# A change to a kernel

A Trainium2 kernel in raw Bass. Each change is traced through the code before it is run; then its result is given, and at the end why.

## The inputs

From the reference program:

~~~python
D_MODEL = 2048
BATCH = 1
SEQ = 256
DEPTH = 1
DEC_BATCH = 8
DEC_SEQ = 8
PAST_LEN = 1024
PAGE_SIZE = 128
N_HEADS = 16
QK_NOPE = 128
QK_ROPE = 64
QK_DIM = QK_NOPE + QK_ROPE
V_DIM = 128
KV_LORA = 512
ROPE_BASE = 10000.0
ATTN_SCALE = QK_DIM ** -0.5
Q_BLOCK = 128
POOL_WINDOWS = (2, 4, 8, 16)
N_POOL_GROUPS = len(POOL_WINDOWS)
POOL_WIDTH = D_MODEL // 2
POOL_GROUP = POOL_WIDTH // N_POOL_GROUPS
POOL_BUF = max(POOL_WINDOWS) - 1
D_FF = 5632
CONV_W = 3
EPS = 1e-6
Q_COLS = N_HEADS * QK_DIM
N_BRANCHES = 2
SPLITS = (Q_COLS, Q_COLS + KV_LORA, Q_COLS + KV_LORA + QK_ROPE, Q_COLS + KV_LORA + QK_ROPE + POOL_WIDTH)
IN_WIDTH = SPLITS[-1] + N_BRANCHES * D_MODEL
kernel_name = 'mla_pool_gated_hybrid_step'
_drawn_inputs = setup_inputs
def setup_inputs(seed: int = 0) -> dict:
    key = jax.random.key(seed)
    ks = jax.random.split(key, 32)
    f32 = jnp.float32
    def nrm(k, shape, scale):
        return jax.random.normal(k, shape, f32) * scale
    n_pages = PAST_LEN // PAGE_SIZE
    n_used = DEC_BATCH * n_pages
    n_phys = (n_used * 5) // 4
    page_table = jax.random.permutation(ks[0], n_phys)[:n_used].reshape(DEC_BATCH, n_pages).astype(jnp.int32)
    L = DEPTH
    return {
        'x_prompt': nrm(ks[1], (BATCH, SEQ, D_MODEL), 1.0),
        'x_sample': nrm(ks[2], (DEC_BATCH, DEC_SEQ, D_MODEL), 1.0),
        'cache_kv_latent': nrm(ks[3], (L, n_phys, PAGE_SIZE, KV_LORA), 1.0),
        'cache_k_rope': nrm(ks[4], (L, n_phys, PAGE_SIZE, QK_ROPE), 1.0),
        'page_table': page_table,
        'state_pool': nrm(ks[5], (L, DEC_BATCH, POOL_BUF, POOL_WIDTH), 1.0),
        'state_conv': nrm(ks[6], (L, DEC_BATCH, CONV_W - 1, D_FF), 1.0),
        'norm_attn_g': 1.0 + nrm(ks[7], (L, D_MODEL), 0.02),
        'w_in': nrm(ks[8], (L, D_MODEL, IN_WIDTH), D_MODEL ** -0.5),
        'b_gates': nrm(ks[9], (L, N_BRANCHES, D_MODEL), 0.02),
        'kv_norm_g': 1.0 + nrm(ks[10], (L, KV_LORA), 0.02),
        'w_uk': nrm(ks[11], (L, KV_LORA, N_HEADS, QK_NOPE), KV_LORA ** -0.5),
        'w_uv': nrm(ks[12], (L, KV_LORA, N_HEADS, V_DIM), KV_LORA ** -0.5),
        'w_attn_out': nrm(ks[13], (L, N_HEADS * V_DIM, D_MODEL), (N_HEADS * V_DIM) ** -0.5),
        'w_pool_group': nrm(ks[14], (L, N_POOL_GROUPS, POOL_GROUP, POOL_GROUP), POOL_GROUP ** -0.5),
        'pool_scale': 1.0 + nrm(ks[15], (L, POOL_WIDTH), 0.02),
        'w_pool_out': nrm(ks[16], (L, POOL_WIDTH, D_MODEL), POOL_WIDTH ** -0.5),
        'w_o': nrm(ks[17], (L, D_MODEL, D_MODEL), D_MODEL ** -0.5),
        'norm_ffn_g': 1.0 + nrm(ks[18], (L, D_MODEL), 0.02),
        'w_up': nrm(ks[19], (L, D_MODEL, 2 * D_FF), D_MODEL ** -0.5),
        'conv_w': nrm(ks[20], (L, CONV_W, D_FF), CONV_W ** -0.5),
        'conv_b': nrm(ks[21], (L, D_FF), 0.02),
        'w_down': nrm(ks[22], (L, D_FF, D_MODEL), D_FF ** -0.5),
        'norm_final_g': 1.0 + nrm(ks[23], (D_MODEL,), 0.02),
    }
def setup_inputs(seed=0):
    import zlib
    import numpy as np
    out = dict(_drawn_inputs(seed))
    spreads = {}
    factors = {'cache_k_rope': 3.878,
     'norm_attn_g': 2.82,
     'b_gates': 8.0,
     'kv_norm_g': 7.349,
     'pool_scale': 6.017,
     'norm_ffn_g': 8.12,
     'conv_b': 20.312,
     'norm_final_g': 23.846}
    for name, (base, spread) in spreads.items():
        noise = np.random.default_rng([zlib.crc32(name.encode()), seed]).standard_normal(out[name].shape)
        drawn = base * np.exp(spread * noise) if base else spread * noise
        out[name] = __import__('jax').numpy.asarray(drawn.astype(out[name].dtype))
    for name, factor in factors.items():
        out[name] = (out[name] * factor).astype(out[name].dtype)
    return out
~~~

## The kernel

This version passes the check below. Parts that the changes do not touch are left out, as marked.

~~~python
from contextlib import ExitStack
import concourse.bass as bass
from concourse import mybir
F32 = mybir.dt.float32
F32R = mybir.dt.float32r
I32 = mybir.dt.int32
ACT = mybir.ActivationFunctionType
ALU = mybir.AluOpType
AX = mybir.AxisListType
P = 128
D, NP, NB, NT = 2048, 256, 8, 8
NS = NB * NT
T = NP + NS
KD = D // P
H, DN, DR, DV, R = 16, 128, 64, 128, 512
RT = R // P
PAST, PAGE = 1024, 128
NPG = PAST // PAGE
PW, BUF = 1024, 15
PT_ = PW // P
FF, CW = 5632, 3
FT = FF // P
SCALE = float(DN + DR) ** -0.5
EPS = 1e-6
NEG = -1e30
SLAB = 16 * P
PSEG, SSEG = BUF + NP, BUF + NT
PEXT = PSEG + NB * SSEG
CPS, CSS = CW - 1 + NP, CW - 1 + NT
CEXT = CPS + NB * CSS
FPC = 4
NCH = FT // FPC
ORDER = [("ckv", 4), ("pool", 8), ("q_rope", 8), ("krope_group", 2), ("gate_b", 16), ("pool_out", 8),
# ... lines 34 to 36 left out
NSLAB = 0
# ... lines 38 to 40 left out
GS = G0["sample"]
NDENSE = NSLAB - 2 * NB
QUAD = NPG // 2
TCOL = R + DR
def dense_index(g):
    return g if g < GS else g - 2 * NB
def split_index(g):
    return g - (4 if g > G0["ukt"] else 0) - (4 if g > G0["uv2"] else 0)
def raw_index(g):
    return dense_index(g) - (2 if g >= G0["ukt"] + 4 else 0) - (2 if g >= G0["uv2"] + 4 else 0)
NWHOLE = G0["ffn"] - split_index(G0["ffn"])
VEC = {}
NVEC = 0
# ... lines 54 to 57 left out
CST = {}
NCST = 0
# ... lines 60 to 63 left out
def program(nc, slabs, x, vecs, consts, cache_t, cache, pages, pool_hist, conv_hist,
# ... lines 65 to 67 left out
    def region(nbytes):
        at = place[0]
        place[0] += nbytes + (-nbytes) % 64
        assert place[0] <= nc.sbuf_usable_end, place
        return at
    def sb(name, shape, dt=F32, at=None):
        n = 4
        for d in shape[1:]:
            n *= d
        return nc.alloc_sbuf_tensor_at(name, shape, dt, offset=region(n) if at is None else at)
    with ExitStack() as ctx:
        def sem(name):
            return ctx.enter_context(nc.semaphore(name))
# ... lines 81 to 99 left out
        TB = KD * T * 4
# ... lines 101 to 104 left out
        ol_reg = region(TB)
        ch_reg = region(2 * RT * T * 4)
        qr_reg = region(8 * T * 4)
        left = region(4096)
        c_raw = [sb("c_raw0", [P, QUAD * R], at=ch_reg), sb("c_raw1", [P, QUAD * R])]
        gate_a = sb("gate_a", [P, KD, T], at=a_reg)
        m_hi = sb("m_hi", [P, KD, T], F32R, at=a_reg)
        op_hi = sb("op_hi", [P, PT_, T], F32R, at=a_reg)
        op_lo = sb("op_lo", [P, PT_, T], F32R, at=a_reg + TB // 2)
        gate_b = sb("gate_b", [P, KD, T], at=b_reg)
        m_lo = sb("m_lo", [P, KD, T], F32R, at=b_reg)
        uext = sb("uext", [P, PT_, PEXT], at=b_reg)
        hist = sb("hist", [P, PT_ * NB, BUF], at=b_reg + PT_ * PEXT * 4)
        pstate = sb("pstate", [P, PT_, 1 + NB, BUF], at=b_reg + PT_ * PEXT * 4)
        h_hi = sb("h_hi", [P, KD, T], F32R, at=r1)
        h_lo = sb("h_lo", [P, KD, T], F32R, at=r1 + TB)
        kT = sb("kT", [P, H, NP], at=r1)
        vv = sb("vv", [P, 2, H * DV], at=r1 + 16384)
        sm = sb("sm", [P, 3, 3 * P], at=r1 + 32768)
        pt = sb("pt", [P, 2, 3 * P], at=r1 + 32768 + 4608)
        qlat = sb("qlat", [P, NB, RT, P], at=r1)
        ola = sb("ola", [P, NB, RT, P], at=r1)
        cnew = sb("cnew", [NT, NB, R], at=r1 + 16384)
        ql_hi = sb("ql_hi", [P, 2, R], F32R, at=r1 + 32768)
        ql_lo = sb("ql_lo", [P, 2, R], F32R, at=r1 + 32768 + 4096)
        xT = sb("xT", [P, KD, T], at=qn_reg)
        ta = sb("pool_ta", [P, 2, PEXT], at=qn_reg)
        tb = sb("pool_tb", [P, 2, PEXT], at=qn_reg + 4096)
        pl = sb("pooled", [P, 2, 2, T], at=qn_reg + 8192)
        op32 = sb("op32", [P, 2, T], at=qn_reg + 14336)
        qn = sb("qn", [P, H, T], at=qn_reg)
        o_hi = sb("o_hi", [P, H, T], F32R, at=qn_reg)
        x1 = sb("x1", [P, KD, T], at=qn_reg)
        sq = sb("sq", [P, KD, T], at=ol_reg)
        p_hi = sb("p_hi", [P, PT_, T], F32R, at=ol_reg)
        p_lo = sb("p_lo", [P, PT_, T], F32R, at=ol_reg + TB // 2)
        o_lo = sb("o_lo", [P, H, T], F32R, at=ol_reg)
        x_again = sb("x_again", [P, KD, T], at=ol_reg)
        c32 = sb("c32", [P, RT, T])
        kr = sb("kr", [P, T])
        c_hi = sb("c_hi", [P, RT, T], F32R, at=ch_reg)
        c_lo = sb("c_lo", [P, RT, T], F32R, at=ch_reg + RT * T * 4)
        m32 = sb("m32", [P, 2, T], at=ch_reg)
        mt = sb("m_tmp", [P, 2, T], at=ch_reg + 4096)
        qr = sb("qr", [P, 8, T], at=qr_reg)
        sp_ = sb("s_probs", [P, PAST + NT], at=qr_reg)
        spt = sb("spt", [P, PAST], at=qr_reg + 4160)
        sptn = sb("s_ptn", [NT, P], at=qr_reg + 4160 + 4096)
        qsw = sb("q_swap", [P, 2, T], at=left)
        qr_s = sb("qr_s", [DR, NB, NT, H], at=left)
        h2_hi = sb("h2_hi", [P, KD, T], F32R, at=r1)
        h2_lo = sb("h2_lo", [P, KD, T], F32R, at=r1 + TB)
        hid_hi = sb("hid_hi", [P, FPC, T], F32R, at=a_reg)
        hid_lo = sb("hid_lo", [P, FPC, T], F32R, at=a_reg + FPC * T * 4)
        aext = sb("aext", [P, 2, CEXT], at=a_reg + 2 * FPC * T * 4)
        cv = sb("cv", [P, 3, CEXT], at=a_reg + 13312)
        silu = sb("silu", [P, 2, CEXT], at=b_reg)
        hid32 = sb("hid32", [P, 2, T], at=b_reg + 4096)
        chist = sb("chist", [P, FT, NB, CW - 1], at=b_reg + 8192)
        cstate = sb("cstate", [P, FT, 1 + NB, CW - 1], at=b_reg + 12288)
        ps = ctx.enter_context(nc.psum_tensor("ps", [P, 8, 512], F32))
        def col(name, i):
            return vec[:, VEC[name] + i:VEC[name] + i + 1]
        def const(name, n=None):
            return cst[:, CST[name]:CST[name] + n]
        ident, ones = const("ident", P), const("ones", P)
        x_in = [sem(f"x_in{i}") for i in range(4)]
        vec_in, hist_in, again_in, chist_in = (sem(n) for n in ("vec_in", "hist_in", "again_in", "chist_in"))
        acc_step = [sem(f"acc_step{i}") for i in range(4)]
        raw_full = [sem("raw_full0"), sem("raw_full1")]
        hi_ready, lo_ready = sem("hi_ready"), sem("lo_ready")
        slab_used, slab_taken = sem("slab_used"), sem("slab_taken")
        sq_done, sum_done, norm, h_32, h_hi_r, h_lo_r = ([sem(f"{n}{i}") for i in range(4)] for n in
                                                         ("sq_done", "sum_done", "norm", "h_32", "h_hi_r", "h_lo_r"))
        u_zero, u_hist, st_done = sem("u_zero"), sem("u_hist"), sem("st_done")
        pool_step, pooled_r, pool_hi, pool_lo = (sem(n) for n in ("pool_step", "pooled_r", "pool_hi", "pool_lo"))
        op_32, op_hi_r, op_lo_r = sem("op_32"), sem("op_hi_r"), sem("op_lo_r")
        kr_copied, kr_step, kr_ready = sem("kr_copied"), sem("kr_step"), sem("kr_ready")
        qr_copied, qr_step, qr_ready = sem("qr_copied"), sem("qr_step"), sem("qr_ready")
        sc_done, sc_masked, mx_done, ex_done, rc_done, pn_done, pt_done, pt_taken, pv_done, ohi_done, olo_done = (
            sem("p_" + n) for n in ("sc_done", "sc_masked", "mx_done", "ex_done", "rc_done", "pn_done", "pt_done",
                                    "pt_taken", "pv_done", "ohi_done", "olo_done"))
        qrs_ready, cn_done, cn_taken = sem("qrs_ready"), sem("cn_done"), sem("cn_taken")
        t_full = [sem("t_full0"), sem("t_full1")]
        c_full, c_used = [sem("c_full0"), sem("c_full1")], sem("c_used")
        (ss_done, sn_done, sx_step, sx_done, sr_step, spn_done, spt_done, spt_act, spt_dve, spv_done, sl_done,
         ql_hi_r, ql_lo_r) = (
            sem("s_" + n) for n in ("ss_done", "sn_done", "sx_step", "sx_done", "sr_step", "spn_done", "spt_done",
                                    "spt_act", "spt_dve", "spv_done", "sl_done", "ql_hi_r", "ql_lo_r"))
        om_hi = sem("om_hi")
        whole_full = [sem("whole_full0"), sem("whole_full1")]
        mg_step, mg_32, mg_hi, mg_lo = sem("mg_step"), sem("mg_32"), sem("mg_hi"), sem("mg_lo")
        ah_ready, a_ready, cv_step, silu_r, hd_32, hd_hi, hd_lo = (
            sem("f_" + n) for n in ("ah_ready", "a_ready", "cv_step", "silu_r", "hd_32",
                                    "hd_hi", "hd_lo"))
        a_zero, cs_done, dn_done, dn_taken = sem("f_a_zero"), sem("f_cs_done"), sem("f_dn_done"), sem("f_dn_taken")
        y_step, out_sem = sem("y_step"), sem("out_sem")
        def page_halves(w, q):
            return (w[q][:, :].rearrange("p (a c) -> p a c", a=QUAD),
                    t_raw[q][:, :].rearrange("p (a c) -> p a c", a=QUAD)[:, :, 0:R])
        block = ctx.enter_context(nc.Block())
        @block.sync
        def _(sp):
            for c in range(4):
                sp.dma_start(xT[:, 4 * c:4 * c + 4, :], x[:, 4 * c:4 * c + 4, :]).then_inc(x_in[c], 16)
            sp.dma_start(raw[0], slabs[0]).then_inc(raw_full[0], 16)
            sp.dma_start(vec[:, :], vecs).then_inc(vec_in, 16)
            sp.dma_start(cst[:, :], consts).then_inc(vec_in, 16)
            sp.dma_start(page_sb[:, :], pages).then_inc(vec_in, 16)
            sp.dma_start(raw[1], slabs[1]).then_inc(raw_full[1], 16)
            sp.dma_start(hist[:, :, :], pool_hist).then_inc(hist_in, 16)
            def stream(g0, g1):
                d0 = dense_index(g0)
                with sp.Fori(d0 // 2, (d0 + g1 - g0) // 2) as i:
                    for s in range(2):
                        sp.wait_ge(lo_ready, i * 2 + (split_index(g0) - d0 + s - 1))
                        sp.dma_start(raw[s], slabs[i * 2 + s]).then_inc(raw_full[s], 16)
            stream(2, G0["ukt"])
            def pages_of(b, q):
                first = b * NPG + q * QUAD
                return nc.values_load_multi_w_load_instructions(
                    page_sb[0:1, first:first + QUAD], engines=(mybir.EngineType.SP,), min_val=0, max_val=n_phys - 1)[1]
            def whole_slabs(name, free):
                for q in range(2):
                    sp.wait_ge(slab_used, free + q + 1)
                    sp.dma_start(whole[2 + q], slabs[dense_index(G0[name] + 2 + q)]).then_inc(whole_full[q], 16)
            def into_raw(g):
                sp.dma_start(raw[g % 2], slabs[dense_index(g)]).then_inc(raw_full[g % 2], 16)
            def by_latent(b, q):
                pages4 = pages_of(b, q)
                for j in range(QUAD):
                    sp.dma_start(t_raw[q][:, j * TCOL:(j + 1) * TCOL],
                                 cache_t[bass.ds(pages4[j], 1)].rearrange("a p c -> (a p) c")).then_inc(t_full[q], 16)
            def by_token(b, q):
                if b:
                    sp.wait_ge(c_used, 2 * (b - 1) + q + 1)
                else:
                    sp.wait_ge(slab_used, G0["ukt"])
                pages4 = pages_of(b, q)
                for j in range(QUAD):
                    sp.dma_start(c_raw[q][:, j * R:(j + 1) * R],
                                 cache[bass.ds(pages4[j], 1)].rearrange("a p c -> (a p) c")).then_inc(c_full[q], 16)
# ... lines 247 to 263 left out
                if i == NB - 1:
                    whole_slabs("uv2", G0["uv2"] - 2)
                if i >= 1:
                    for q in range(2):
                        by_token(i, q)
            for q in range(2):
                sp.wait_ge(slab_used, G0["uv2"] + q + 1)
                into_raw(G0["attn_out"] + q)
            stream(G0["attn_out"] + 2, NSLAB)
            sp.wait_ge(cs_done, 2 * FT)
            sp.dma_start(conv_out, cstate[:, :, :, :]).then_inc(out_sem, 16)
            for k in range(4):
                sp.wait_ge(y_step, 4 * (k + 1))
                sp.dma_start(y[:, 4 * k:4 * k + 4, :], x1[:, 4 * k:4 * k + 4, :]).then_inc(out_sem, 16)
            sp.wait_ge(st_done, 16)
            sp.wait_ge(out_sem, 16 * 7)
        @block.gpsimd
        def _(pool):
            def halves_lo(n, lo, src, hi):
                for k in range(KD):
                    pool.wait_ge(h_hi_r[n], k + 1)
                    nc.gpsimd.tensor_tensor(lo[:, k, :], src[:, k, :], hi[:, k, :], ALU.subtract).then_inc(h_lo_r[n], 1)
            halves_lo(0, h_lo, xT, h_hi)
            pool.wait_ge(hist_in, 16)
            sample = uext[:, :, PSEG:].rearrange("p a (b t) -> p a b t", b=NB)
            hv = hist[:, :, :].rearrange("p (a b) t -> p a b t", a=PT_)
            nc.gpsimd.memset(uext[:, :, 0:BUF], 0.0).then_inc(u_zero, 1)
            for a in range(PT_):
                last = nc.gpsimd.tensor_copy(sample[:, a, :, 0:BUF], hv[:, a])
                last.then_inc(u_zero, 1)
            pool.wait_ge(u_zero, 1 + PT_)
            pool.wait_ge(slab_taken, G0["q_rope"])
            nc.gpsimd.tensor_copy(pstate[:, :, 0, :], uext[:, :, NP:NP + BUF]).then_inc(u_hist, 1)
            for half in range(2):
                a0 = half * PT_ // 2
                for a in range(a0, a0 + PT_ // 2):
                    last = nc.gpsimd.tensor_copy(pstate[:, a, 1:, :], sample[:, a, :, NT:NT + BUF])
                last.then_inc(u_hist, 1)
            pool.wait_ge(qr_ready, 2 + 8)
            pool.wait_ge(kr_ready, 1)
            for odd in range(2):
                pool.wait_ge(u_hist, 3) if odd == 0 else pool.wait_ge(qrs_ready, 1)
                for j in range(8):
                    last = nc.gpsimd.tensor_copy(qr_s[:, :, :, 2 * j + odd], qr[64 * odd:64 * odd + 64, j, NP:T]
                                                 .rearrange("p (b t) -> p b t", b=NB))
                last.then_inc(qrs_ready, 1)
            pool.wait_ge(qrs_ready, 2)
            for b in range(NB):
                pool.wait_ge(ql_hi_r, b + 1)
                nc.gpsimd.tensor_tensor(ql_lo[:, b % 2, :], qlat[:, b, :, :].rearrange("p j c -> p (j c)"),
                                        ql_hi[:, b % 2, :], ALU.subtract).then_inc(ql_lo_r, 1)
            halves_lo(2, h2_lo, sq, h2_hi)
            pool.wait_ge(chist_in, 16)
            pool.wait_ge(slab_used, G0["ffn"])
            for s in range(2):
                nc.gpsimd.memset(aext[:, s, 0:CW - 1], 0.0).then_inc(a_zero, 1)
            sa = [aext[:, s, CPS:].rearrange("p (b t) -> p b t", b=NB) for s in range(2)]
            def history(f, s):
                nc.gpsimd.tensor_copy(sa[s][:, :, 0:CW - 1], chist[:, bass.ds(f, 1), :, :].rearrange(
                    "p a b t -> p (a b) t")).then_inc(ah_ready, 1)
            def state(f, s):
                nc.gpsimd.tensor_copy(cstate[:, bass.ds(f, 1), 0, :], aext[:, s:s + 1, NP:CPS]).then_inc(cs_done, 1)
                nc.gpsimd.tensor_copy(cstate[:, bass.ds(f, 1), 1:, :].rearrange("p a b t -> p (a b) t"),
                                      sa[s][:, :, NT:CSS]).then_inc(cs_done, 1)
            for s in range(2):
                history(s, s)
            with pool.Fori(0, FT // 2 - 1) as i:
                for s in range(2):
                    pool.wait_ge(a_ready, i * 2 + (s + 1))
                    state(i * 2 + s, s)
                    pool.wait_ge(cv_step, i * 6 + 3 * (s + 1))
                    history(i * 2 + (s + 2), s)
            for s in range(2):
                pool.wait_ge(a_ready, FT - 1 + s)
                state(FT - 2 + s, s)
        @block.scalar
        def _(act):
            def copy(out, in_):
                return nc.scalar.activation(out, in_, ACT.Copy)
            def split(g):
                if 0 <= g - GS < 2 * NB:
                    act.wait_ge(t_full[g % 2], 64 * ((g - GS) // 2 + 1))
                    copy(*page_halves(w_hi, g % 2)).then_inc(hi_ready, 1)
                else:
                    act.wait_ge(raw_full[g % 2], 16 * (raw_index(g) // 2 + 1))
                    copy(w_hi[g % 2][:, :], raw[g % 2]).then_inc(hi_ready, 1)
            def steps(name, take, last=False):
                g0 = G0[name]
                n = dict(ORDER)[name]
                with act.Fori(0, n // 2) as i:
                    for s in range(2):
                        act.wait_ge(slab_used, i * 2 + (g0 + s + 1))
                        act.wait_ge(raw_full[s], i * 16 + 16 * (raw_index(g0 + 2) // 2 + 1))
                        copy(w_hi[s][:, :], raw[s]).then_inc(hi_ready, 1)
                        take(i, s)
            def split_after(g):
                act.wait_ge(slab_used, g + 1)
                split(g + 2)
            def square(n, src, k):
                nc.scalar.activation(sq[:, k, :], src[:, k, :], ACT.Square).then_inc(sq_done[n], 1)
            def root(n):
                act.wait_ge(norm[n], 1)
                nc.scalar.activation(rstd[:, :], nv[:, :], ACT.Sqrt).then_inc(norm[n], 1)
            def halves_hi(n, out, src, tiles):
                for k in range(tiles):
                    act.wait_ge(h_32[n], k + 1)
                    copy(out[:, k, :], src[:, k, :]).then_inc(h_hi_r[n], 1)
# ... lines 371 to 402 left out
            def gate(buf, bias):
                def take(i, s):
                    k = i * 2 + s
                    nc.scalar.activation(buf[:, bass.ds(k, 1), :].rearrange("p a t -> p (a t)"), ps[:, s, 0:T],
                                         ACT.Sigmoid, bias=vec[:, bass.ds(i * 2 + (s + VEC[bias]), 1)]
                                         ).then_inc(slab_taken, 1)
                return take
            def take_rope(i, s):
                j = i * 2 + s
                act.wait_ge(qr_ready, i * 2 + (s + 1))
                copy(qr[:, bass.ds(j, 1), :].rearrange("p a t -> p (a t)"), ps[:, s, 0:T])
                for q in range(4):
                    last = copy(qsw[32 * q:32 * q + 32, s, :], ps[32 * (q ^ 1):32 * (q ^ 1) + 32, s, 0:T])
                last.then_inc(slab_taken, 1)
# ... lines 417 to 419 left out
            act.wait_ge(qr_ready, 2 + 8)
            copy(kr[:, :], ps[:, 0, 0:T]).then_inc(kr_copied, 1)
            for q in range(4):
                last = copy(qsw[32 * q:32 * q + 32, 0, :], ps[32 * (q ^ 1):32 * (q ^ 1) + 32, 0, 0:T])
# ... lines 424 to 426 left out
            act.dma_start(kv_out, c32[:, :, :]).then_inc(out_sem, 16)
            act.wait_ge(kr_ready, 1)
            act.dma_start(kr_out, kr[0:DR, :]).then_inc(out_sem, 16)
            act.wait_ge(u_hist, 3)
            act.dma_start(pool_out, pstate[:, :, :, :]).then_inc(st_done, 16)
# ... lines 432 to 494 left out
            def query_hi(b):
                copy(ql_hi[:, b % 2, :], qlat[:, b, :, :].rearrange("p j c -> p (j c)")).then_inc(ql_hi_r, 1)
# ... lines 497 to 529 left out
            def take_merged(i, s):
                act.wait_ge(mg_32, i * 2 + (s + 1))
                copy(m_hi[:, bass.ds(i * 2 + s, 1), :].rearrange("p a t -> p (a t)"), m32[:, s, :]).then_inc(mg_hi, 1)
# ... lines 533 to 535 left out
            def take_o(i, s):
                k = i * 2 + s
                act.wait_ge(slab_taken, i * 2 + (G0["w_o"] + s + 1))
                nc.scalar.activation(sq[:, bass.ds(k, 1), :], x1[:, bass.ds(k, 1), :], ACT.Square).then_inc(sq_done[2], 1)
# ... lines 540 to 570 left out
            with act.Fori(0, NCH - 1) as c:
                chunk(c, False)
            chunk(NCH - 1, True)
            root(3)
        @block.vector
        def _(dve):
            def tt(out, a, b, op):
                return nc.vector.tensor_tensor(out, a, b, op)
            def lo_of(s):
                tt(w_lo[s][:, :], raw[s], w_hi[s][:, :], ALU.subtract).then_inc(lo_ready, 1)
            def split(g):
                dve.wait_ge(hi_ready, split_index(g) + 1)
                if 0 <= g - GS < 2 * NB:
                    for f in range(2):
                        nc.vector.tensor_copy(k_rope[g % 2][:, :, f * DR:f * DR + DR],
                                              t_raw[g % 2][f * DR:f * DR + DR, :].rearrange(
                                                  "p (a c) -> p a c", a=QUAD)[:, :, R:])
                    out, src = page_halves(w_lo, g % 2)
                    tt(out, src, page_halves(w_hi, g % 2)[0], ALU.subtract).then_inc(lo_ready, 1)
                else:
                    lo_of(g % 2)
            def acc_start(n):
                nc.vector.memset(na[:, :], 0.0).then_inc(acc_step[n], 1)
            def acc_add(n, k):
                dve.wait_ge(sq_done[n], k + 1)
                dve.wait_ge(acc_step[n], k + 1)
                tile = sq[:, k, :] if isinstance(k, int) else sq[:, bass.ds(k, 1), :].rearrange("p a t -> p (a t)")
                tt(na[:, :], na[:, :], tile, ALU.add).then_inc(acc_step[n], 1)
            def steps(name, take):
                g0 = G0[name]
                with dve.Fori(0, dict(ORDER)[name] // 2) as i:
                    for s in range(2):
                        dve.wait_ge(hi_ready, i * 2 + (split_index(g0 + 1) + s + 2))
                        lo_of(s)
                        take(i, s)
            def rsqrt(n, width):
                dve.wait_ge(sum_done[n], 1)
                nc.vector.tensor_scalar(nv[:, :], ps[:, 7, 0:T], 1.0 / width, EPS, ALU.mult,
                                        ALU.add).then_inc(norm[n], 1)
                dve.wait_ge(norm[n], 2)
                nc.vector.reciprocal(rstd[:, :], rstd[:, :]).then_inc(norm[n], 1)
                dve.wait_ge(norm[n], 3)
                tt(na[:, :], rstd[:, :], rstd[:, :], ALU.mult).then_inc(norm[n], 1)
                dve.wait_ge(norm[n], 4)
                tt(na[:, :], na[:, :], nv[:, :], ALU.mult).then_inc(norm[n], 1)
                dve.wait_ge(norm[n], 5)
                nc.vector.tensor_scalar(na[:, :], na[:, :], -0.5, 1.5, ALU.mult, ALU.add).then_inc(norm[n], 1)
                dve.wait_ge(norm[n], 6)
                tt(rstd[:, :], rstd[:, :], na[:, :], ALU.mult).then_inc(norm[n], 1)
                dve.wait_ge(norm[n], 7)
            def normed(n, out, src, gain, tiles, done):
                for k in range(tiles):
                    nc.vector.scalar_tensor_tensor(out=out[:, k, :], in0=src[:, k, :], scalar=col(gain, k),
                                                   in1=rstd[:, :], op0=ALU.mult, op1=ALU.mult).then_inc(done, 1)
            def halves_lo(n, lo, src, hi, tiles):
                for k in range(tiles):
                    dve.wait_ge(h_hi_r[n], k + 1)
                    tt(lo[:, k, :], src[:, k, :], hi[:, k, :], ALU.subtract).then_inc(h_lo_r[n], 1)
# ... lines 629 to 638 left out
            def pool_group(j):
# ... lines 640 to 659 left out
                for a in range(2):
                    for lo, hi, o in ((BUF + w - 1, PSEG, w - 1),):
                        nc.vector.scalar_tensor_tensor(out=out[:, a, o:NP], in0=cur[:, a, lo:hi], scalar=1.0 / w,
                                                       in1=src[:, a, lo:hi], op0=ALU.mult, op1=ALU.subtract)
                    seg = [z[:, a, PSEG:].rearrange("p (b t) -> p b t", b=NB)[:, :, BUF:] for z in (cur, src)]
                    nc.vector.scalar_tensor_tensor(out=out[:, a, NP:T].rearrange("p (b t) -> p b t", b=NB),
                                                   in0=seg[0], scalar=1.0 / w, in1=seg[1], op0=ALU.mult,
                                                   op1=ALU.subtract)
# ... lines 668 to 674 left out
            def pool_low(j):
                dve.wait_ge(pool_hi, j + 1)
                tt(p_lo[:, 2 * j:2 * j + 2, :], pl[:, j % 2, :, :], p_hi[:, 2 * j:2 * j + 2, :], ALU.subtract
                   ).then_inc(pool_lo, 1)
            for t in range(PT_):
                g = G0["pool"] + t
                split(g + 2)
                if t == 0:
                    acc_start(1)
                    for k in range(RT):
                        acc_add(1, k)
                if t == 1:
                    rsqrt(1, R)
                    normed(1, c32, c32, "g_kv", RT, h_32[1])
                if t == 2:
                    dve.wait_ge(h_32[1], RT)
                    for k in range(RT):
                        dve.wait_ge(h_hi_r[1], k + 1)
                        tt(c_lo[:, k, :], c32[:, k, :], c_hi[:, k, :], ALU.subtract).then_inc(norm[1], 1)
                if t % 2 == 0 and t:
                    if t >= 4:
                        pool_low(t // 2 - 2)
                    pool_group(t // 2 - 1)
            for s in range(2):
                nc.vector.memset(nmx[:, s:s + 1], 0.0).then_inc(qr_ready, 1)
            pool_low(2)
            pool_group(3)
            pool_low(3)
            def take_rope(i, s):
                dve.wait_ge(slab_taken, i * 2 + (G0["q_rope"] + s + 1))
                t = qr[:, bass.ds(i * 2 + s, 1), :].rearrange("p a t -> p (a t)")
                tt(t, t, const("cos", T), ALU.mult).then_inc(qr_step, 1)
                tt(qsw[:, s, :], qsw[:, s, :], const("sin", T), ALU.mult).then_inc(qr_step, 1)
                dve.wait_ge(qr_step, i * 4 + 2 * (s + 1))
                tt(t, t, qsw[:, s, :], ALU.add).then_inc(qr_ready, 1)
            steps("q_rope", take_rope)
            g = G0["krope_group"]
            split(g + 2)
            dve.wait_ge(slab_taken, g + 1)
            tt(kr[:, :], kr[:, :], const("cos", T), ALU.mult).then_inc(kr_step, 1)
            tt(qsw[:, 0, :], qsw[:, 0, :], const("sin", T), ALU.mult).then_inc(kr_step, 1)
            dve.wait_ge(kr_step, 2)
            tt(kr[:, :], kr[:, :], qsw[:, 0, :], ALU.add).then_inc(kr_ready, 1)
            split(g + 3)
            for t in range(PT_):
                dve.wait_ge(op_hi_r, t + 1)
                tt(op_lo[:, t, :], op32[:, t % 2, :], op_hi[:, t, :], ALU.subtract).then_inc(op_lo_r, 1)
            dve.wait_ge(op_lo_r, PT_)
            nc.vector.memset(nmx[:, 0:1], 0.0).then_inc(slab_taken, 1)
            steps("gate_b", lambda i, s: None)
            dve.wait_ge(slab_taken, G0["pool_out"])
            def take_pool_out(i, s):
                dve.wait_ge(slab_used, i * 2 + (G0["pool_out"] + s + 1))
                for j in range(2):
                    g = gate_b[:, bass.ds(i * 4 + (2 * s + j), 1), :].rearrange("p a t -> p (a t)")
                    last = tt(g, ps[:, s + 2 * j, 0:T], g, ALU.mult)
                last.then_inc(slab_taken, 1)
            steps("pool_out", take_pool_out)
            steps("gate_a", lambda i, s: None)
            steps("q_nope", lambda i, s: None)
            for j in range(6):
                split(G0["uk"] + 2 + j)
            for i in range(H + 4):
                if i < H:
                    dve.wait_ge(sc_done, i + 1)
                    if i >= 3:
                        dve.wait_ge(pt_done, i - 2)
                    nc.vector.scalar_tensor_tensor(out=sm[:, i % 3, :], in0=ps[:, 2 + i % 2, 0:3 * P], scalar=SCALE,
                                                   in1=const("mask", 3 * P), op0=ALU.mult, op1=ALU.add
                                                   ).then_inc(sc_masked, 1)
                    dve.wait_ge(sc_masked, i + 1)
                    for q in range(2):
                        c0, c1 = (0, P) if q == 0 else (P, 3 * P)
                        nc.vector.tensor_reduce(nmx[:, 2 * i + q:2 * i + q + 1], sm[:, i % 3, c0:c1], AX.X, ALU.max,
                                                negate=True).then_inc(mx_done, 1)
                if 1 <= i < H + 1:
                    h = i - 1
                    dve.wait_ge(ex_done, 2 * (h + 1))
                    nc.vector.reciprocal(rinv[:, 2 * h:2 * h + 2], rsum[:, 2 * h:2 * h + 2]).then_inc(rc_done, 1)
                    dve.wait_ge(rc_done, h + 1)
                    for q in range(2):
                        c0, c1 = (0, P) if q == 0 else (P, 3 * P)
                        nc.vector.tensor_scalar(sm[:, h % 3, c0:c1], sm[:, h % 3, c0:c1],
                                                rinv[:, 2 * h + q:2 * h + q + 1], None, ALU.mult).then_inc(pn_done, 1)
                if i >= 4:
# ... lines 760 to 765 left out
            for i in range(NB + 1):
                if i:
                    dve.wait_ge(spt_done, i)
                    nc.vector.tensor_copy(spt[:, PAST // 2:], ps[:, 5, :]).then_inc(spt_dve, 1)
                if i < NB:
                    if i + 1 < NB:
# ... lines 772 to 774 left out
                    b0 = 2 * (i % 2)
                    nc.vector.tensor_reduce(smx[:, i, 0:1], ps[:, b0:b0 + 2, :], AX.XY, ALU.max).then_inc(sx_step, 1)
                    dve.wait_ge(sx_step, 4 * i + 1)
                    dve.wait_ge(sn_done, i + 1)
                    nc.vector.tensor_reduce(smx[:, i, 9:10], smx[:, i, 0:1 + NT], AX.X, ALU.max).then_inc(sx_step, 1)
                    dve.wait_ge(sx_step, 4 * i + 2)
                    nc.vector.tensor_scalar(smx[:, i, 10:11], smx[:, i, 9:10], -SCALE, None, ALU.mult
                                            ).then_inc(sx_step, 2)
                    if i + 1 < NB:
# ... lines 784 to 786 left out
                    dve.wait_ge(sr_step, 2 * i + 1)
                    nc.vector.reciprocal(ssum[:, i, 3:4], ssum[:, i, 2:3]).then_inc(sr_step, 1)
                    dve.wait_ge(sr_step, 2 * i + 2)
                    nc.vector.tensor_scalar(sp_[:, :], sp_[:, :], ssum[:, i, 3:4], None, ALU.mult).then_inc(spn_done, 1)
            nc.vector.memset(nmx[:, 0:1], 0.0).then_inc(slab_taken, 2 * NB)
            for j in range(4):
                g = G0["uv2"] + j
# ... lines 794 to 798 left out
            def take_merged(i, s):
                k = i * 2 + s
                dve.wait_ge(slab_used, i * 2 + (G0["attn_out"] + s + 1))
                tt(mt[:, s, :], ps[:, s, 0:T], gate_a[:, bass.ds(k, 1), :].rearrange("p a t -> p (a t)"), ALU.mult
                   ).then_inc(slab_taken, 1)
                dve.wait_ge(slab_taken, i * 2 + (G0["attn_out"] + s + 1))
                tt(m32[:, s, :], mt[:, s, :], gate_b[:, bass.ds(k, 1), :].rearrange("p a t -> p (a t)"), ALU.add
                   ).then_inc(mg_32, 1)
                dve.wait_ge(mg_hi, i * 2 + (s + 1))
                tt(m_lo[:, bass.ds(k, 1), :].rearrange("p a t -> p (a t)"), m32[:, s, :],
                   m_hi[:, bass.ds(k, 1), :].rearrange("p a t -> p (a t)"), ALU.subtract).then_inc(mg_lo, 1)
            steps("attn_out", take_merged)
            dve.wait_ge(again_in, 16)
            def take_o(i, s):
                k = i * 2 + s
                dve.wait_ge(slab_used, i * 2 + (G0["w_o"] + s + 1))
                tt(x1[:, bass.ds(k, 1), :].rearrange("p a t -> p (a t)"), ps[:, s, 0:T],
                   x_again[:, bass.ds(k, 1), :].rearrange("p a t -> p (a t)"), ALU.add).then_inc(slab_taken, 1)
                acc_add(2, k)
# ... lines 818 to 820 left out
            normed(2, sq, x1, "g_ffn", KD, h_32[2])
            nc.vector.memset(nmx[:, 1:2], 0.0).then_inc(dn_taken, 16)
            def chunk(c, last_chunk):
                for l in range(12):
# ... lines 825 to 827 left out
                    if l < 8 and s:
                        vb = 2 * (f % 2) + 1
                        dve.wait_ge(slab_used, g + 1)
                        dve.wait_ge(silu_r, c * FPC + (f + 1))
                        nc.vector.tensor_tensor(hid32[:, f % 2, 0:NP], ps[:, vb, 0:NP], silu[:, f % 2, CW - 1:CPS],
                                                ALU.mult)
                        tt(hid32[:, f % 2, NP:T].rearrange("p (b t) -> p b t", b=NB),
# ... lines 835 to 855 left out
                    if l < 8 and not s:
# ... lines 857 to 859 left out
                        for j in range(CW):
# ... lines 861 to 863 left out
                            if j == 0:
                                nc.vector.tensor_scalar(dst, src, w, None, ALU.mult).then_inc(cv_step, 1)
                            else:
                                dve.wait_ge(cv_step, c * 3 * FPC + (3 * f + j))
                                nc.vector.scalar_tensor_tensor(out=dst, in0=src, scalar=w, in1=cv[:, j - 1, CW - 1:],
                                                               op0=ALU.mult, op1=ALU.add).then_inc(cv_step, 1)
            with dve.Fori(0, NCH - 1) as c:
                chunk(c, False)
            acc_start(3)
            chunk(NCH - 1, True)
            rsqrt(3, D)
            for k in range(KD):
                nc.vector.scalar_tensor_tensor(out=x1[:, k, :], in0=x1[:, k, :], scalar=col("g_fin", k),
                                               in1=rstd[:, :], op0=ALU.mult, op1=ALU.mult).then_inc(y_step, 1)
        @block.tensor
        def _(pe):
            def mm(out, a, b, start, stop, **kw):
                return nc.tensor.matmul(out, a, b, start=start, stop=stop, **kw)
            def blk(w, n, m=1):
                return w[:, n * P:(n + m) * P]
            def slab(s, g, outs, per_out=False, before=None, free=True, whole_before=0):
                pe.wait_ge(hi_ready, g + (1 - whole_before))
                if free:
# ... lines 887 to 889 left out
                def high(out, terms):
                    for k, (w, hi, lo) in enumerate(terms):
                        if before is not None:
                            before(k)
                        mm(out, w(w_hi[s]), hi, k == 0, False)
                        mm(out, w(w_hi[s]), lo, False, False)
                def low(out, terms):
                    for k, (w, hi, lo) in enumerate(terms):
                        last = mm(out, w(w_lo[s]), hi, False, k == len(terms) - 1)
                    return last
                if per_out:
# ... lines 901 to 910 left out
            def wb(n, m=1):
                return lambda w: blk(w, n, m)
            def dense(s, hi, lo):
                return [(ps[:, s, 0:T], [(wb(k), hi[:, k, :], lo[:, k, :]) for k in range(KD)])]
            def group(name, outs_of, before=None, **kw):
                g0 = G0[name]
                kw["whole_before"] = g0 - split_index(g0)
                if before is not None:
                    slab(0, g0, outs_of(0), before=before, **kw)
                    slab(1, g0 + 1, outs_of(1), **kw)
                with pe.Fori(0 if before is None else 1, dict(ORDER)[name] // 2) as i:
                    for s in range(2):
                        slab(s, i * 2 + (g0 + s), outs_of(s), **kw)
            def sum_squares(n, tiles):
                pe.wait_ge(acc_step[n], tiles + 1)
                mm(ps[:, 7, 0:T], ones, na[:, :], True, True).then_inc(sum_done[n], 1)
            pe.wait_ge(vec_in, 48)
            sum_squares(0, KD)
            def wait_h(n):
                def before(k):
                    pe.wait_ge(h_hi_r[n], k + 1)
                    pe.wait_ge(h_lo_r[n], k + 1)
                return before
# ... lines 934 to 948 left out
            pe.wait_ge(pool_hi, 4)
            pe.wait_ge(pool_lo, 4)
            pe.wait_ge(hi_ready, g + 2)
            pe.wait_ge(lo_ready, g + 2)
            pe.wait_ge(slab_taken, g)
            for t in (1, 2, 3, 4, 5, 6, 7, 0):
                if t == 0:
                    pe.wait_ge(slab_taken, g + 1)
                for k in range(2):
                    j = 2 * (t // 2) + k
                    mm(ps[:, t, 0:T], blk(w_hi[1], 2 * t + k), p_hi[:, j, :], k == 0, False)
                    mm(ps[:, t, 0:T], blk(w_hi[1], 2 * t + k), p_lo[:, j, :], False, False)
                    last = mm(ps[:, t, 0:T], blk(w_lo[1], 2 * t + k), p_hi[:, j, :], False, k == 1)
            last.then_inc(slab_used, 1)
            pe.wait_ge(op_32, 2)
            group("gate_b", lambda s: dense(s, h_hi, h_lo))
            group("pool_out", lambda s: [(ps[:, s + 2 * j, 0:T], [(wb(8 * j + k), op_hi[:, k, :], op_lo[:, k, :])
                                                                  for k in range(PT_)]) for j in range(2)])
            for name in ("gate_a", "q_nope"):
                group(name, lambda s: dense(s, h_hi, h_lo))
            for j in range(4):
                g = G0["uk"] + j
                slab(g % 2, g, [(ps[:, g % 2 + 2 * (hh // 2), (hh % 2) * NP:(hh % 2) * NP + NP],
                                 [(wb(4 * hh + r), c_hi[:, r, 0:NP], c_lo[:, r, 0:NP]) for r in range(RT)])
                                for hh in range(4)], per_out=True)
            for j in range(4):
                g = G0["uv"] + j
                s = g % 2
                pe.wait_ge(hi_ready, g + 1)
                pe.wait_ge(lo_ready, g + 1)
                pe.wait_ge(slab_taken, g - 1)
                for q in range(2):
                    for r in range(RT):
                        ch, cl = c_hi[:, r, q * P:q * P + P], c_lo[:, r, q * P:q * P + P]
                        mm(ps[:, s + 2 * q, :], ch, blk(w_hi[s], 4 * r, 4), r == 0, False)
                        mm(ps[:, s + 2 * q, :], cl, blk(w_hi[s], 4 * r, 4), False, False)
                        last = mm(ps[:, s + 2 * q, :], ch, blk(w_lo[s], 4 * r, 4), False, r == RT - 1)
                last.then_inc(slab_used, 1)
            pe.wait_ge(slab_taken, G0["ukt"])
            pe.wait_ge(kr_ready, 1)
            for i in range(H + 3):
                if i < H:
                    if i >= 2:
                        pe.wait_ge(sc_masked, i - 1)
                    r0 = 64 * (i % 2)
                    for q in range(2):
                        out = ps[:, 2 + i % 2, q * P:q * P + (q + 1) * P]
                        mm(out, qn[:, i, q * P:q * P + P], kT[:, i, 0:(q + 1) * P], True, False)
                        last = mm(out, qr[r0:r0 + 64, i // 2, q * P:q * P + P], kr[r0:r0 + 64, 0:(q + 1) * P],
                                  False, True)
                    last.then_inc(sc_done, 1)
                if 2 <= i < H + 2:
                    h = i - 2
                    pe.wait_ge(pn_done, 2 * (h + 1))
                    if h >= 2:
                        pe.wait_ge(pt_taken, h - 1)
                    for q in range(3):
                        last = nc.tensor.transpose(ps[:, 4 + h % 2, q * P:q * P + P], sm[:, h % 3, q * P:q * P + P],
                                                   ident)
                    last.then_inc(pt_done, 1)
                if i >= 3:
                    h = i - 3
                    pe.wait_ge(pt_taken, h + 1)
                    if h >= 2:
                        pe.wait_ge(olo_done, h - 1)
                    out = ps[:, 6 + h % 2, :]
                    mm(out[:, 0:NP], vv[:, 0, h * DV:(h + 1) * DV], pt[:, h % 2, 0:NP], True, False)
                    mm(out[:, P:NP], vv[:, 1, h * DV:(h + 1) * DV], pt[:, h % 2, NP:3 * P], False, True
                       ).then_inc(pv_done, 1)
            for b in range(NB):
                if b < 4:
                    pe.wait_ge(olo_done, H)
                else:
                    pe.wait_ge(cn_taken, b - 3)
                for r in range(RT):
                    last = nc.tensor.transpose(ps[0:NT, 4 + b % 4, r * P:r * P + P],
                                               c32[:, r, NP + NT * b:NP + NT * (b + 1)], ident)
                last.then_inc(cn_done, 1)
            pe.wait_ge(sc_masked, H)
            def slab_ready(g, j, nth):
                if j < 2:
                    pe.wait_ge(raw_full[j], 16 * (raw_index(g) // 2 + 1))
                else:
                    pe.wait_ge(whole_full[j % 2], 16 * nth)
                pe.wait_ge(slab_taken, g - 1)
            for j in range(4):
                g = G0["ukt"] + j
                slab_ready(g, j, 1)
                for hh in range(4):
                    for r in range(RT):
                        c0 = (hh % 2) * 256 + r * NS
                        last = mm(ps[:, g % 2 + 2 * (hh // 2), c0:c0 + NS], blk(whole[j], 4 * hh + r),
                                  qn[:, 4 * j + hh, NP:T], True, True)
                last.then_inc(slab_used, 1)
            pe.wait_ge(cn_taken, NB)
            pe.wait_ge(qrs_ready, 2)
            pe.wait_ge(slab_taken, GS)
            def score(b, q):
# ... lines 1047 to 1054 left out
                for r in range(RT):
                    mm(o3, ql_hi[:, b % 2, r * P:(r + 1) * P], hi[r], r == 0, False)
                    mm(o3, ql_lo[:, b % 2, r * P:(r + 1) * P], hi[r], False, False)
                pe.wait_ge(lo_ready, split_index(g) + 1)
                for r in range(RT):
                    mm(o3, ql_hi[:, b % 2, r * P:(r + 1) * P], lo[r], False, False)
                mm(out, qr_s[:, b, :, :].rearrange("p t h -> p (t h)"), k_rope[q][:, :, :].rearrange("p a t -> p (a t)"),
                   False, True).then_inc(slab_used, 1)
            def values(b, q):
                pe.wait_ge(c_full[q], 64 * (b + 1))
                for a in range(QUAD):
                    pg = q * QUAD + a
                    for r in range(RT):
                        last = mm(ps[:, 6, r * P:r * P + P], c_raw[q][:, a * R + r * P:a * R + r * P + P],
                                  spt[:, pg * P:pg * P + P], pg == 0 and r == 0, False, skip_group_check=True)
                last.then_inc(c_used, 1)
            for i in range(NB + 1):
# ... lines 1072 to 1082 left out
                if i < NB:
# ... lines 1084 to 1088 left out
                    for r in range(RT):
                        mm(out, qlat[:, i, r, :], c32[:, r, t0:t0 + NT], r == 0, False)
                    mm(out, qr_s[0:DR, i, :, :].rearrange("p t h -> p (t h)"), kr[0:DR, t0:t0 + NT], False, True
                       ).then_inc(ss_done, 1)
                if i:
# ... lines 1094 to 1099 left out
                    for r in range(RT):
                        last = mm(ps[:, 6, r * P:r * P + P], cnew[:, b, r * P:r * P + P], sptn[:, :], False,
                                  r == RT - 1, skip_group_check=True)
                    last.then_inc(spv_done, 1)
            pe.wait_ge(sl_done, NB)
            for j in range(4):
                g = G0["uv2"] + j
                slab_ready(g, j, 2)
                for hh in range(4):
                    for r in range(RT):
                        last = mm(ps[:, g % 2, hh * NS:(hh + 1) * NS].rearrange("p (b t) -> p b t", b=NB),
                                  blk(whole[j], 4 * r + hh), ola[:, :, r, (4 * j + hh) * NT:(4 * j + hh + 1) * NT],
                                  r == 0, r == RT - 1)
# ... lines 1113 to 1119 left out
            with pe.Fori(0, NCH) as c:
# ... lines 1121 to 1132 left out
                for d in range(4):
# ... lines 1134 to 1140 left out
                    for n, k in order:
# ... lines 1142 to 1147 left out
                        w = 4 * n + k
                        mm(out, blk(w_hi[s], w), hid_hi[:, k, :], k == 0, False)
                        mm(out, blk(w_hi[s], w), hid_lo[:, k, :], False, False)
                        last = mm(out, blk(w_lo[s], w), hid_hi[:, k, :], False, k == FPC - 1)
                        if k == FPC - 1:
                            last.then_inc(dn_done if n < 3 else slab_used, 1)
            sum_squares(3, KD)
def _tables():
# ... lines 1156 to 1159 left out
    pos = np.concatenate([np.arange(NP), np.tile(PAST + np.arange(NT), NB)]).astype(np.float32)
    ang = (pos[None, :] * inv[:, None]).astype(np.float32).astype(np.float64)
    t[:, CST["cos"]:CST["cos"] + T] = np.tile(np.cos(ang), (4, 1))
# ... lines 1163 to 1175 left out
    def put(name, blocks, off=0):
        g = dense_index(G0[name]) + off
        out[g:g + len(blocks)] = blocks.transpose(0, 2, 1, 3)
    def tiles(w):
        return w.reshape(w.shape[0] // P, P, w.shape[1] // P, P).transpose(2, 0, 1, 3)
# ... lines 1181 to 1206 left out
def kernel(x_prompt, x_sample, cache_kv_latent, cache_k_rope, page_table, state_pool, state_conv, norm_attn_g, w_in,
# ... lines 1208 to 1212 left out
    def arr(a):
        return np.asarray(a)
    def cols(*vs):
        return np.concatenate([arr(v).reshape(-1, P).T for v in vs], 1)
# ... lines 1217 to 1235 left out
    aps = [nc.dram_tensor("in_" + n, a.shape, mybir.dt.from_np(a.dtype), kind="ExternalInput").ap()
           for n, a in ins.items()]
    shapes = {"y": (P, KD, T), "kv": (P, RT, T), "kr": (DR, T), "pool": (P, PT_, 1 + NB, BUF),
              "conv": (P, FT, 1 + NB, CW - 1)}
    aps += [nc.dram_tensor("out_" + n, s, F32, kind="ExternalOutput").ap() for n, s in shapes.items()]
# ... lines 1241 to 1243 left out
    kv = r["out_kv"].transpose(2, 1, 0).reshape(T, R)
    kr = r["out_kr"].T
    pool = r["out_pool"].transpose(2, 3, 1, 0).reshape(1 + NB, BUF, PW)
    conv = r["out_conv"].transpose(2, 3, 1, 0).reshape(1 + NB, CW - 1, FF)
    return (yy[:NP].reshape(1, NP, D), yy[NP:].reshape(NB, NT, D),
            kv[:NP].reshape(1, 1, NP, R), kr[:NP].reshape(1, 1, NP, DR),
            kv[NP:].reshape(1, NB, NT, R), kr[NP:].reshape(1, NB, NT, DR),
            pool[:1].reshape(1, 1, BUF, PW), pool[1:].reshape(1, NB, BUF, PW),
            conv[:1].reshape(1, 1, CW - 1, FF), conv[1:].reshape(1, NB, CW - 1, FF))
~~~

## The check

Each version is built for the chip and then run in the instruction-level simulator with its race detector on. The run must end, and the outputs must be finite and agree with the reference within bounds. A version can fail by a data race, a semaphore race, a deadlock, NaN or inf, wrong values, a read of memory that it has not written, or a refusal by the build. The simulator fills memory that was never written with NaN and refuses most reads of bytes that still belong to an earlier tile.

## Change 1, to the kernel above

~~~diff
--- before.py
+++ after.py
@@ -142,6 +142,7 @@
         x_again = sb("x_again", [P, KD, T], at=ol_reg)
         c32 = sb("c32", [P, RT, T])
         kr = sb("kr", [P, T])
+        kr_half = sb("kr_half", [P, 2, NP])
         c_hi = sb("c_hi", [P, RT, T], F32R, at=ch_reg)
         c_lo = sb("c_lo", [P, RT, T], F32R, at=ch_reg + RT * T * 4)
         m32 = sb("m32", [P, 2, T], at=ch_reg)
@@ -180,6 +181,7 @@
         pool_step, pooled_r, pool_hi, pool_lo = (sem(n) for n in ("pool_step", "pooled_r", "pool_hi", "pool_lo"))
         op_32, op_hi_r, op_lo_r = sem("op_32"), sem("op_hi_r"), sem("op_lo_r")
         kr_copied, kr_step, kr_ready = sem("kr_copied"), sem("kr_step"), sem("kr_ready")
+        kr_halves = sem("kr_halves")
         qr_copied, qr_step, qr_ready = sem("qr_copied"), sem("qr_step"), sem("qr_ready")
         sc_done, sc_masked, mx_done, ex_done, rc_done, pn_done, pt_done, pt_taken, pv_done, ohi_done, olo_done = (
             sem("p_" + n) for n in ("sc_done", "sc_masked", "mx_done", "ex_done", "rc_done", "pn_done", "pt_done",
@@ -716,6 +718,11 @@
             dve.wait_ge(kr_step, 2)
             tt(kr[:, :], kr[:, :], qsw[:, 0, :], ALU.add).then_inc(kr_ready, 1)
             split(g + 3)
+            dve.wait_ge(kr_ready, 1)
+            for odd in range(2):
+                here, other = 64 * odd, 64 * (1 - odd)
+                nc.vector.memset(kr_half[other:other + 64, odd, :], 0.0)
+                nc.vector.tensor_copy(kr_half[here:here + 64, odd, :], kr[here:here + 64, 0:NP]).then_inc(kr_halves, 1)
             for t in range(PT_):
                 dve.wait_ge(op_hi_r, t + 1)
                 tt(op_lo[:, t, :], op32[:, t % 2, :], op_hi[:, t, :], ALU.subtract).then_inc(op_lo_r, 1)
@@ -986,16 +993,15 @@
                 last.then_inc(slab_used, 1)
             pe.wait_ge(slab_taken, G0["ukt"])
             pe.wait_ge(kr_ready, 1)
+            pe.wait_ge(kr_halves, 2)
             for i in range(H + 3):
                 if i < H:
                     if i >= 2:
                         pe.wait_ge(sc_masked, i - 1)
-                    r0 = 64 * (i % 2)
                     for q in range(2):
                         out = ps[:, 2 + i % 2, q * P:q * P + (q + 1) * P]
                         mm(out, qn[:, i, q * P:q * P + P], kT[:, i, 0:(q + 1) * P], True, False)
-                        last = mm(out, qr[r0:r0 + 64, i // 2, q * P:q * P + P], kr[r0:r0 + 64, 0:(q + 1) * P],
-                                  False, True)
+                        last = mm(out, qr[:, i // 2, q * P:q * P + P], kr_half[:, i % 2, 0:(q + 1) * P], False, True)
                     last.then_inc(sc_done, 1)
                 if 2 <= i < H + 2:
                     h = i - 2
~~~

### Trace

1. The hunks in order:
   - SBUF tensor `kr_half`, shape [P, 2, NP], is allocated without `at=`, after `kr`.
   - Semaphore `kr_halves` is new.
   - Vector, after `split(g + 3)`: a wait on `kr_ready`, then per `odd` a memset and a copy into `kr_half`, incrementing `kr_halves`.
   - Tensor: `pe.wait_ge(kr_halves, 2)`. The score matmul now takes all 128 rows of `qr` and `kr_half[:, i % 2]`, with output bank 2 + i % 2.

2. Values. For `odd=0`, rows 64:128 of slot 0 are zeroed and rows 0:64 take `kr[0:64, 0:NP]`. For `odd=1`, rows 0:64 of slot 1 are zeroed and rows 64:128 take `kr[64:128, 0:NP]`. Head i=0 reads tile 0 and slot 0; i=7 reads tile 3 and slot 1; i=15 reads tile 7 and slot 1. The unwanted 64 rows of `qr` hold the other head of the pair and meet zeros. Widths are 128 for q=0 and 256 for q=1, both inside NP=256. The sum is the old one.

3. Is the unwanted half of `qr` written? `copy(qr[:, bass.ds(j, 1), :]...)` writes 128 partitions for j 0..7, and `take_rope` rewrites them in place. The rope increments of `qr_ready` precede `kr`'s rope on the Vector queue, and `kr_halves` is raised later still. Both halves are finite.

4. Does `kr_halves` cover the memsets? Each memset is followed on the strict FIFO Vector engine by the copy carrying the increment, and their rows are disjoint. The value 2 comes only after the second copy. The read of `kr` follows `dve.wait_ge(kr_ready, 1)`, whose producer is the tt with `.then_inc(kr_ready, 1)`. No later printed write to `kr` exists.

5. Could the new waits form a cycle? The wait on `kr_ready` follows its own producer. The Tensor wait sits after `slab_taken >= G0["ukt"]`, far beyond `krope_group`. The Vector block needs nothing from that later Tensor work. No cycle appears.

6. Operands: the Vector ops are in SBUF with input and output on the same start partition, 0 or 64. The matmul operands are F32, K=128, and both start at partition 0. These are legal shapes, and the group still starts with the `qn` matmul and stops with the second.

7. Space: `kr_half` has its own region, 2·256·4 = 2048 bytes per partition, checked by `assert place[0] <= nc.sbuf_usable_end`. TB = 16·320·4 = 20480. `a_reg`, `b_reg`, `qn_reg` and `ol_reg` need one TB each, and `r1` needs two (`h_lo` at `r1 + TB`): 6·20480 = 122880. `ch_reg` is 10240, `qr_reg` 10240, `left` 4096: 147456. `c_raw1` is 4·512·4 = 8192: 155648. `c32` 5120 and `kr` 1280: 162048.

8. The working tensors of the omitted lines are sized from their uses. Two `w_hi` and two `w_lo` at SLAB·4 = 8192 make 32768: 194816. Two `t_raw` of 4·576·4 = 9216 make 18432: 213248, with `raw` taken as a view of them and `whole` as a view of existing buffers. Two `k_rope` of 4·128·4 make 4096: 217344. The constants `ident`, `ones`, `cos`, `sin`, `mask` are 128+128+320+320+384 = 1280 words, 5120 bytes: 222464.

9. `vec` needs about 16+4+16+16 gains, 32 gate biases, 132 conv weights, 44 conv biases and 8 pool scales: 268 words, 1088 bytes padded, 223552. `na`, `nv`, `rstd` are each 320 words, 3840 together: 227392. `page_sb` is 256: 227648. `nmx`, `rsum`, `rinv` are about 128 each, `smx` about 384, `ssum` 128: about 228544.

10. Against which limit? The Trainium skill's SBUF page gives 224 KiB active per partition, 229376 bytes, and about 208 KiB (212992) after descriptor scratch. The passing sum already exceeds 212992, so this build's limit must be higher, at most 229376. That leaves about 832 bytes. With 2048 more the sum is about 230592, some 1200 bytes over. Could aliasing in the omitted lines give that back? `k_rope`, `na`, `nv` and `rstd` seem to be placed before most shared regions exist, but the lines are unseen, so this stays an estimate.

11. Semaphores: one more name, against the 256 on the core, of which some are reserved. The printed names, arrays included, come to under that, so this count does not bind.

12. Weighing: order, values and operand shapes close. The riskiest access is the full-height `kr_half` read, covered by `pe.wait_ge(kr_halves, 2)`. The allocation is met first, at build time, and the byte sum crosses the physical partition size. The forecast is a refusal by the `region` assert, with the omitted allocations as the remaining doubt.

Verdict before the run: the build refuses it (chance of passing: 25 in 100).

### Result

The version passed the check. It also gave the right result on a Trainium2 chip.

## Why change 1 passed

A near version failed with a data race:

~~~text
RaceCondition: Serialization hazard (Pool instruction with Q7 core 4 writing SBUF partitions 64-79 then Pool instruction with Q7 core 0 writing SBUF partitions 64-79): the earlier instruction is Pool instruction #39 and engine Pool is only synchronized with Pool instructions through #30 when the current instruction issues; two Q7 cores both reading, or both writing, the same 16 SBUF partitions at the same time can corrupt data and hang the Pool engine (seen on trn2 hardware). Make the Pool engine wait for the earlier instruction's completion before it issues the current one.
Earlier instruction:
[cut]
~~~

From that version to this one:

~~~diff
--- before.py
+++ after.py
@@ -304,9 +304,4 @@
             pool.wait_ge(qr_ready, 2 + 8)
             pool.wait_ge(kr_ready, 1)
-            for odd in range(2):
-                other = 64 * (1 - odd)
-                nc.gpsimd.memset(kr_half[other:other + 64, odd, :], 0.0).then_inc(kr_halves, 1)
-                nc.gpsimd.tensor_copy(kr_half[64 * odd:64 * odd + 64, odd, :], kr[64 * odd:64 * odd + 64, 0:NP]
-                                      ).then_inc(kr_halves, 1)
             for odd in range(2):
                 pool.wait_ge(u_hist, 3) if odd == 0 else pool.wait_ge(qrs_ready, 1)
@@ -724,4 +719,9 @@
             tt(kr[:, :], kr[:, :], qsw[:, 0, :], ALU.add).then_inc(kr_ready, 1)
             split(g + 3)
+            dve.wait_ge(kr_ready, 1)
+            for odd in range(2):
+                here, other = 64 * odd, 64 * (1 - odd)
+                nc.vector.memset(kr_half[other:other + 64, odd, :], 0.0)
+                nc.vector.tensor_copy(kr_half[here:here + 64, odd, :], kr[here:here + 64, 0:NP]).then_inc(kr_halves, 1)
             for t in range(PT_):
                 dve.wait_ge(op_hi_r, t + 1)
@@ -994,5 +994,5 @@
             pe.wait_ge(slab_taken, G0["ukt"])
             pe.wait_ge(kr_ready, 1)
-            pe.wait_ge(kr_halves, 4)
+            pe.wait_ge(kr_halves, 2)
             for i in range(H + 3):
                 if i < H:
~~~

The easiest place to break was who fills `kr_half`. The near version put memsets and copies on Pool, ahead of `pool.wait_ge(u_hist, 3)`. Its memset for `odd=0` writes from partition 64, so Q7 core 0 writes 64-79. The message (pair cut) says an earlier instruction #39 had core 4 writing those partitions, with Pool synchronized only through #30. #39 is likely the last `pstate` copy: one `pstate[:, :, 0, :]` copy plus eight sample copies make nine instructions after the `u_zero` wait, matching 31 to 39. The `qr_ready` and `kr_ready` waits say nothing of those. The deciding rule, from the message, is that two Q7 cores must not both write the same 16 partitions unordered.

In the passing version Vector does this work and Pool meets the `u_hist` wait first.

On Vector each memset has no increment. By the Vector page's held model, each copy's output starts in a different quadrant from its memset (0 after 64, then 64 after 0), so the copy starts only when the memset has finished. Then `pe.wait_ge(kr_halves, 2)` covers all four writes. The read of `kr` follows `dve.wait_ge(kr_ready, 1)`. Zero rows cancel the other head's written, finite `qr` rows, so the score is unchanged.

The trace in hindsight. Step 10 decided wrongly. It said "The passing sum already exceeds 212992, so this build's limit must be higher" and treated a reconstructed total as a measurement. The sum's arithmetic is consistent (228544, then 230592, 1216 over 229376), but steps 8 and 9 guessed that `w_hi`, `w_lo`, `t_raw`, `k_rope`, `na`, `nv`, `rstd` and the rest each own separate bytes. The printed code aliases heavily through `at=`, so a total that guesses at unprinted allocations could not support a refusal. Step 12 repeats the error when it says that the byte sum crosses the physical partition size and forecasts a refusal by the `region` assert. The run shows the allocation fits.

Step 4 reached a true result by a sound reason: on the strict FIFO Vector engine the copy carrying the increment follows the memset, so its increment covers the memset too. Steps 2, 3, 5 and 6 hold. No step asked why the fill is not on Pool, where half-height writes bring the core map in.

To carry over. When half-partition fills are added, check which engine runs them: on Pool, a start at partition 64 changes which core writes 64-79, so a wait or an explicit drain must stand before it if an earlier Pool instruction in which another core writes those partitions is not yet known complete; on Vector, an increment-free memset is covered by the increment on the next copy. A total guessed from unprinted allocations is no ground for a refusal.
